# A change to a kernel

A Trainium2 kernel in raw Bass. Each change is traced through the code before it is run; then its result is given, and at the end why.

## The inputs

From the reference program:

~~~python
D_MODEL = 1024
BATCH = 1
SEQ = 1024
DEPTH = 1
DEC_BATCH = 8
DEC_SEQ = 1
PAST_LEN = 1024
PAGE_SIZE = 128
N_META = 16
BLOCK = 128
FOX_HEADS = 8
FOX_DH = 64
FOX_W = FOX_HEADS * FOX_DH
GLA_HEADS = 4
GLA_DK = 64
GLA_DV = 128
GLA_K = GLA_HEADS * GLA_DK
GLA_V = GLA_HEADS * GLA_DV
GLA_RANK = 16
GLA_TAU = 16.0
D_FF = ((-(-8 * D_MODEL // 3) + 255) // 256) * 256
LN_EPS = 1e-5
NORM_EPS = 1e-6
NEG_INF = -1e30
ALPHA = (2.0 * DEPTH) ** 0.25
BETA = (8.0 * DEPTH) ** -0.25
IN_SPLITS = (FOX_W, FOX_W, FOX_W, FOX_HEADS, GLA_K, GLA_K, GLA_V, GLA_V, GLA_RANK, D_MODEL, D_MODEL)
N_IN = sum(IN_SPLITS)
kernel_name = 'fox_gla_hybrid_step'
_drawn_inputs = setup_inputs
def setup_inputs(seed: int = 0) -> dict:
    key = jax.random.key(seed)
    ks = jax.random.split(key, 24)
    n_pages = PAST_LEN // PAGE_SIZE
    n_used = DEC_BATCH * n_pages
    n_pool = n_used + max(1, n_used // 4)
    nrm = lambda k, shape, s: jax.random.normal(k, shape, jnp.float32) * s
    page_table = jax.random.permutation(ks[5], n_pool)[:n_used].reshape(DEC_BATCH, n_pages).astype(jnp.int32)
    return {
        'x_prompt': nrm(ks[0], (BATCH, SEQ, D_MODEL), 1.0),
        'x_sample': nrm(ks[1], (DEC_BATCH, DEC_SEQ, D_MODEL), 1.0),
        'cache_k': nrm(ks[2], (DEPTH, n_pool, PAGE_SIZE, FOX_HEADS, FOX_DH), 1.0),
        'cache_v': nrm(ks[3], (DEPTH, n_pool, PAGE_SIZE, FOX_HEADS, FOX_DH), 1.0),
        'cache_lf': jax.nn.log_sigmoid(nrm(ks[4], (DEPTH, n_pool, PAGE_SIZE, FOX_HEADS), 1.0)),
        'state_gla': nrm(ks[6], (DEPTH, DEC_BATCH, GLA_HEADS, GLA_DK, GLA_DV), 1.0),
        'page_table': page_table,
        'meta': nrm(ks[7], (N_META, D_MODEL), 1.0),
        'w_in': nrm(ks[8], (DEPTH, D_MODEL, N_IN), D_MODEL ** -0.5),
        'b_f': nrm(ks[9], (DEPTH, FOX_HEADS), 0.1),
        'w_a2': nrm(ks[10], (DEPTH, GLA_RANK, GLA_K), GLA_RANK ** -0.5),
        'b_a': nrm(ks[11], (DEPTH, GLA_K), 0.1),
        'gla_norm_g': 1.0 + nrm(ks[12], (DEPTH, GLA_DV), 0.1),
        'w_pa': nrm(ks[13], (DEPTH, FOX_W, D_MODEL), FOX_W ** -0.5),
        'w_pb': nrm(ks[14], (DEPTH, GLA_V, D_MODEL), GLA_V ** -0.5),
        'w_o': nrm(ks[15], (DEPTH, D_MODEL, D_MODEL), D_MODEL ** -0.5 * BETA),
        'ln1_g': 1.0 + nrm(ks[16], (DEPTH, D_MODEL), 0.1),
        'ln1_b': nrm(ks[17], (DEPTH, D_MODEL), 0.05),
        'w_gate': nrm(ks[18], (DEPTH, D_MODEL, D_FF), D_MODEL ** -0.5),
        'w_up': nrm(ks[19], (DEPTH, D_MODEL, D_FF), D_MODEL ** -0.5),
        'w_down': nrm(ks[20], (DEPTH, D_FF, D_MODEL), D_FF ** -0.5 * BETA),
        'ln2_g': 1.0 + nrm(ks[21], (DEPTH, D_MODEL), 0.1),
        'ln2_b': nrm(ks[22], (DEPTH, D_MODEL), 0.05),
    }
def setup_inputs(seed=0):
    import zlib
    import numpy as np
    out = dict(_drawn_inputs(seed))
    spreads = {}
    factors = {'gla_norm_g': 3.72}
    for name, (base, spread) in spreads.items():
        noise = np.random.default_rng([zlib.crc32(name.encode()), seed]).standard_normal(out[name].shape)
        drawn = base * np.exp(spread * noise) if base else spread * noise
        out[name] = jnp.asarray(drawn.astype(out[name].dtype))
    for name, factor in factors.items():
        out[name] = (out[name] * factor).astype(out[name].dtype)
    return out
~~~

## The kernel

This version passes the check below. Parts that the changes do not touch are left out, as marked.

~~~python
from contextlib import ExitStack
import numpy as np
import concourse.bass as bass
from concourse import mybir
F32 = mybir.dt.float32
F32R = mybir.dt.float32r
BF16 = mybir.dt.bfloat16
I32 = mybir.dt.int32
ALU = mybir.AluOpType
ACT = mybir.ActivationFunctionType
AX = mybir.AxisListType.X
P = 128
D = 1024
KT = D // P
META, SEQ, NB = 16, 1024, 8
TP = META + SEQ
T = TP + NB
NT = 9
TAIL = TP - 8 * P
CHUNKS = [(0, 352), (352, 352), (704, 344)]
FH, DH = 8, 64
FW = FH * DH
GH, GDK, GDV = 4, 64, 128
GK, GV = GH * GDK, GH * GDV
RANK = 16
TAU = 16.0
DFF = 2816
PAGE, NPAGE = 128, 8
NPOOL = 80
ALPHA = 2.0 ** 0.25
NEG = -1e30
O_FA = 3 * FW
O_QB = O_FA + FH
O_KB = O_QB + GK
O_VB = O_KB + GK
O_RB = O_VB + GV
# ... lines 37 to 39 left out
RING = 3
PAN_QKV = 1
PAN_GLA = PAN_QKV + 12
# ... lines 43 to 65 left out
TILES = probability_tiles()
# ... lines 67 to 73 left out
class Banks:
    def __init__(self):
        self.n, self.at, self.per = [0] * 8, None, [0] * 8
    def loop(self, register, per):
        self.base, self.at, self.per = list(self.n), register, per
    def end(self, times):
        assert [a - b for a, b in zip(self.n, self.base)] == self.per, (self.n, self.base, self.per)
        self.n = [b + times * p for b, p in zip(self.base, self.per)]
        self.at, self.per = None, [0] * 8
    def before(self, b):
        return self.n[b] + (self.at * self.per[b] if self.at is not None and self.per[b] else 0)
    def after(self, b):
        return self.n[b] + 1 + (self.at * self.per[b] if self.at is not None and self.per[b] else 0)
# ... lines 87 to 91 left out
G_LG, G_KTURN, G_VTURN = [6, 7, 6], [6, 7, 6], [[7, 6, 7], [6, 7, 6]]
G_VB, G_OS = [6, 7, 6, 7], 6
GLA_PER = [9, 4, 8, 4, 9, 8, 15, 11]
FFN_PER = [5, 5, 5, 5, 5, 5, 3, 3]
# ... lines 96 to 101 stand in the diff
    es = ExitStack()
    with es:
        sems = {}
        def sem(name):
            if name not in sems:
                sems[name] = es.enter_context(nc.semaphore(name))
            return sems[name]
        bank_full = [sem(f"bank_full{b}") for b in range(8)]
        bank_free = [sem(f"bank_free{b}") for b in range(8)]
        raw_loaded = [sem(f"raw_loaded{s}") for s in range(RING)]
        psum = es.enter_context(nc.psum_tensor("psum", [P, 8, 512], F32))
        top = [-(-nc.sbuf_base // 32) * 32]
        def size(shape, dt):
            n = int(np.prod(shape[1:])) * (2 if dt == BF16 else 4)
            return -(-n // 32) * 32
# ... lines 117 to 120 left out
        def region(offset, limit):
            at = [offset]
            def put(name, shape, dt=F32):
                t = nc.alloc_sbuf_tensor_at(name, shape, dt, offset=at[0])
                at[0] += size(shape, dt)
                assert at[0] <= offset + limit, (name, at[0] - offset, limit)
                return t
            return put
# ... lines 129 to 140 left out
        pages = keep("pages", [1, NB * NPAGE], I32)
        eps = keep("eps", [P, 2])
        OHB = top[0]
        oh = keep("oh", [P, 8, T], F32R)
        OLB = top[0]
        ol = keep("ol", [P, 8, T], F32R)
        R1 = top[0]
        R1N = (nc.sbuf_usable_end - R1) // 32 * 32
        HALF = 4 * T * 4
        EARLY, WA = size([P, P], F32) + 3 * size([P, P], BF16), size([RANK, GK], F32)
        e = region(R1 + R1N - EARLY - WA, EARLY + WA)
        low = e("low", [P, P])
# ... lines 153 to 156 left out
        RE = R1 + R1N - EARLY - WA
        at_a = lambda: region(OHB + HALF, HALF)
        at_b = lambda: region(OLB + HALF, HALF)
# ... lines 160 to 165 left out
        alrT = c("alrT", [RANK, T])
        sq_tok, skv = c("sq_tok", [NB, FW]), c("skv", [32 + NB, FW])
        lfp = c("lfp", [P, NB, NPAGE, FH])
        svT = c("svT", [P, 4, NB])
        slf = c("slf", [NB, FH])
        C_AFTER = R1 + size([P, T], F32) + 3 * size([NB, FW], F32) + 128 + 32
        qh, ql, kh, kl = (a(x, [P, T], F32R) for x in ("qh", "ql", "kh", "kl"))
        cb, vh, vl = b("cb", [P, 2, TP]), b("vh", [P, T], F32R), b("vl", [P, T], F32R)
        vx, k_tok = c("vx", [P, NT, 3 * DH]), c("k_tok", [P, NT, P])
        pt, of = c("pt", [P, RING_P, SEG]), c("of", [P, 2, SEG])
        nmT = c("nmT", [2, 2, SEG], F32R)
# ... lines 177 to 190 stand in the diff
        sself = rest("sself", [NB, FH])
        onum = rest("onum", [P, 4, NB])
        gated = nc.alloc_sbuf_tensor_at("gated", [P, 4, T], F32, offset=R1 + R1N - WA - HALF)
        a, b, c = at_a(), at_b(), region(R1 + size([P, T], F32), R1N - WA - HALF - size([P, T], F32))
        qe, ke, go = a("qe", [P, T]), a("ke", [P, T]), a("go", [P, 2, T])
        gx, gy = b("gx", [P, T]), b("gy", [P, T])
        gsq = nc.alloc_sbuf_tensor_at("gsq", [P, 2, T], F32, offset=OLB + HALF)
# ... lines 198 to 203 left out
        wai, bai = c("wai", [RANK, P]), c("bai", [P, 1])
# ... lines 205 to 208 left out
        z = region(OHB, 16 * T * 4)
        hh, hl = z("hh", [P, 2, T], F32R), z("hl", [P, 2, T], F32R)
        sg, hf = z("sg", [P, 2, T]), z("hf", [P, 2, 352])
        ysq, yrst = z("ysq", [P, 2, KT, 352]), z("yrst", [P, T])
        yout = z("yout", [P, 2, D])
        negc_dram = nc.dram_tensor("negc_scratch", [FH, TP], F32, kind="Internal").ap()
        def bank(b):
            return psum[:, b, :]
        def wt(buf, slot, k):
            return buf[:, slot, k * P:(k + 1) * P]
        def f(ap):
# ... lines 220 to 235 stand in the diff
        def _(sp):
            def small(dst, src):
                sp.dma_start(dst, src, allow_slow_non_contiguous=True).then_inc(sem("params_loaded"), 16)
            def halves(slot, parts):
                for dst, src in parts:
                    sp.dma_start(dst, src).then_inc(raw_loaded[slot], 16)
            def columns(slot, w, col):
                src = w.rearrange("(k p) n -> p k n", p=P)
                dst = raw[:, slot, :].rearrange("p (k n) -> p k n", n=P)
                halves(slot, [(dst[:, 4 * m:4 * m + 4, :], src[:, 4 * m:4 * m + 4, bass.ds(col, P)])
                              for m in range(2)])
            def panel_free(p):
                if isinstance(p, int) and p < RING:
                    return
                sp.wait_ge(sem("panel_split"), p - RING + 1)
                if not isinstance(p, int):
                    apart(sp)
            for t in range(NT):
                rows = P if t < 8 else TAIL + NB
                if t == 0:
                    sp.dma_start(xstage[0:META, 0, :], IN["meta"]).then_inc(sem("x_loaded0"), 16)
# ... lines 257 to 266 left out
            sp.wait_ge(sem("narrow_zeroed"), 1)
# ... lines 268 to 285 left out
            sp.wait_ge(sem("negc_ready"), 1)
            sp.dma_start(negc_dram, negc[:, :]).then_inc(sem("negc_stored"), 16)
            sp.wait_ge(sem("negc_stored"), 16)
            sp.wait_ge(sem("negc_turned"), 1)
            spread(0)
            def page(n, p):
                at = n * NPAGE + p
                return sp.value_load(pages[0:1, at:at + 1], min_val=0, max_val=NPOOL - 1)
            sp.wait_ge(sem("params_loaded"), 16 * 9)
# ... lines 295 to 299 left out
            def store_pair(j):
                sp.wait_ge(sem("tok_ready"), 2 * j + 2)
# ... lines 302 to 308 left out
                for h in range(2):
                    sp.dma_start(o[0:8 * P, bass.ds(P * j + DH * h, DH)].rearrange("(t p) c -> p t c", p=P),
                                 vx[:, 0:8, 2 * DH * h:2 * DH * h + DH]).then_inc(sem("kv_stored"), 16)
                    sp.dma_start(o[8 * P:TP, bass.ds(P * j + DH * h, DH)],
                                 vx[0:TAIL, 8, 2 * DH * h:2 * DH * h + DH]).then_inc(sem("kv_stored"), 16)
            with sp.Fori(1, 4) as j:
                for m in range(3):
                    panel_free(PAN_QKV + 3 * j + m)
                    columns((1 + m) % RING, w_in, FW * m + P * j)
                store_pair(j - 1)
                sp.wait_ge(sem("scores_read"), NI * j)
# ... lines 320 to 348 stand in the diff
                panel_free(PAN_MERGE + 3 * m)
                columns(1, w_in, O_GA + P * m)
                panel_free(PAN_MERGE + 3 * m + 1)
                columns(2, w_in, O_GB + P * m)
                panel_free(PAN_MERGE + 3 * m + 2)
                dst = raw[:, 0, :].rearrange("p (k n) -> p k n", n=P)
                halves(0, [(dst[:, 4 * g:4 * g + 4, :],
                            IN[name][0].rearrange("(k p) n -> p k n", p=P)[:, :, bass.ds(P * m, P)])
                           for g, name in enumerate(["w_pa", "w_pb"])])
            with sp.Fori(0, KT) as m:
# ... lines 359 to 373 left out
        def _(pool):
# ... lines 375 to 405 left out
            def split(s, use, p):
                pool.wait_ge(raw_loaded[s], 32 * use)
                if not (isinstance(p, int) and p < RING):
                    pool.wait_ge(sem("panel_used"), p - RING + 1)
# ... lines 410 to 420 left out
        def _(pe):
            B = Banks()
            mm = nc.tensor.matmul
            def take(b):
                if isinstance(B.before(b), int) and B.before(b) == 0:
                    return
                pe.wait_ge(bank_free[b], B.before(b))
            def give(b, ins):
                ins.then_inc(bank_full[b], 1)
                B.use(b)
            def settled(b):
                pe.wait_ge(bank_free[b], B.before(b))
            def job(p, slot, banks, ks, xs, release=True, before_chunk=None, half=None, after=None):
                if p is not None:
                    pe.wait_ge(sem("panel_split"), p + 1)
                for c, (c0, cw) in enumerate(CHUNKS):
                    b = banks[c]
                    take(b)
                    if before_chunk is not None:
                        before_chunk(c)
                    out = psum[:, b, 0:cw]
                    for n, k in enumerate(ks):
                        w = (wt(wh, slot, k), wt(wl, slot, k))
                        x = [h[:, xs[1][n], c0:c0 + cw] for h in xs[0]]
                        first = mm(out, w[0], x[0], start=(n == 0), stop=False)
                        if release and c == 0 and n == 0:
                            first.then_inc(sem("panel_used"), 1)
                        mm(out, w[0], x[1], start=False, stop=False)
                        last = mm(out, w[1], x[0], start=False, stop=(n == len(ks) - 1))
                        if half is not None and n == 3:
                            half(c)
                    give(b, last)
                    if after is not None:
                        after(c)
            X8 = ((xh, xl), list(range(8)))
            ALL8 = list(range(8))
# ... lines 457 to 504 left out
            with pe.Fori(0, 4) as j:
                B.loop(j, PAIR_PER)
                p = PAN_QKV + 3 * j
                def scores(n, at=0):
# ... lines 509 to 513 left out
                    if nk > 2 * 512:
                        pe.wait_ge(sem("rows_ready"), GROUPS * j + sum(x <= at for x in ROWS_AT) + 1)
# ... lines 516 to 560 left out
                def mix(x):
                    k, l, h, t, c0, n, end = TILES[x]
# ... lines 563 to 599 left out
                        mix(x - LAG)
                for x in range(NTILE - LAG, NTILE):
                    mix(x)
# ... lines 603 to 615 stand in the diff
                      start=True, stop=True)
            give(2, last)
            take(3)
            pe.wait_ge(sem("dself_ready"), 2)
            pe.wait_ge(sem("lfs_ready"), 1)
# ... lines 621 to 627 stand in the diff
            take(4)
            pe.wait_ge(sem("mx_ready"), 1)
            last = nc.tensor.transpose(psum[0:64, 4, 0:P], mx[:, :, :].rearrange("q b h -> q (b h)"), ident[:, :])
            give(4, last)
            take(5)
            pe.wait_ge(sem("dmx_ready"), 1)
            last = mm(psum[:, 5, 0:64], ones[0:64, :], dmx[:, :], start=True, stop=True)
            give(5, last)
            take(6)
            pe.wait_ge(sem("sprobs_ready"), 2)
            last = mm(bank(6), ones[:, :], flat(ss), start=True, stop=True)
            give(6, last)
# ... lines 640 to 649 stand in the diff
                settled(n % 2)
                for m in range(4):
                    last = mm(psum[:, 7, m * NB + n:m * NB + n + 1], own_v[n % 2][:, m * P:(m + 1) * P],
                              ones[0:FH, 0:1], start=True, stop=True)
                return last
            for n in range(NB):
                sample_values(n)
# ... lines 657 to 679 stand in the diff
                for b in B3:
                    settled(b)
                turn((gvT,), G_VTURN[1], [(gvT,)])
                for b in range(8):
                    settled(b)
                def within(c):
                    n, b = width(c), 2 * (c % 2)
                    cols = slice(c * P, c * P + n)
                    take(b)
# ... lines 689 to 728 left out
                for h in range(2):
                    rows = slice(64 * h, 64 * h + 64)
                    for n in range(NB):
                        last = mm(psum[:, G_OS + h, n:n + 1], sst[rows, n, :],
                                  qe[rows, TP + n:TP + n + 1], start=True, stop=True)
                give(G_OS, last)
                for h in range(2):
                    for c, (c0, cw) in enumerate(CHUNKS):
                        b = (A3, B3)[h][c]
                        take(b)
                        if h == 0 and c == 0:
                            for q in (0, 2, 4, 5, 6):
# ... lines 741 to 747 stand in the diff
                job(p, 1, A3, ALL8, X8)
                job(p + 1, 2, B3, ALL8, X8)
                pe.wait_ge(sem("o_split"), 4)
                job(p + 2, 0, A3, [0, 1, 2, 3], ((oh, ol), [0, 1, 2, 3]))
                job(None, 0, B3, [4, 5, 6, 7], ((oh, ol), [4, 5, 6, 7]), release=False)
                B.end(KT)
            for m in range(KT):
                job(PAN_O + m, (PAN_O + m) % RING, (A3, B3)[m % 2], ALL8, ((oh, ol), ALL8),
                    before_chunk=(lambda c: pe.wait_ge(sem("mixed_split"), 2 * (c + 1))) if m == 0 else None)
            def norm_sums(tag):
                for c, (c0, cw) in enumerate(CHUNKS):
# ... lines 759 to 811 left out
        def _(act):
            B = Banks()
            do = nc.scalar.activation
            def filled(b):
                act.wait_ge(bank_full[b], B.after(b))
            def read(b, ins):
                ins.then_inc(bank_free[b], 1)
                B.use(b)
            def settled(b):
                act.wait_ge(bank_free[b], B.before(b))
            def skip(banks):
                for b in banks:
                    B.use(b)
# ... lines 825 to 848 left out
            act.dma_start(lf_out[0:8 * P, :].rearrange("(t p) h -> p t h", p=P), lf_tok[:, 0:8, :])\
                .then_inc(sem("lf_stored"), 16)
            act.dma_start(lf_out[8 * P:TP, :], lf_tok[0:TAIL, 8, :]).then_inc(sem("lf_stored"), 16)
            act.dma_start(OUT["lf_sample"][0, :, 0, :], slf[:, :]).then_inc(sem("lf_stored"), 16)
            with act.Fori(0, 4) as j:
# ... lines 854 to 886 left out
                act.sem_inc(sem("tok_ready"), 2)
# ... lines 888 to 907 left out
                B.end(4)
            act.wait_ge(sem("sv_ready"), 4)
            settled(6)
            act.dma_start(OUT["v_sample"][0, :, 0, :, :].rearrange("b h d -> b (h d)"), skv[32:32 + NB, :])\
                .then_inc(sem("skv_stored"), 16)
            act.dma_start(OUT["k_sample"][0, :, 0, :, :].rearrange("b h d -> b (h d)"), skv[0:NB, :])\
# ... lines 914 to 936 stand in the diff
                    filled(b)
                    do(gy[:, c0:c0 + cw], psum[:, b, 0:cw], ACT.Abs, bias=bai[:, 0:1])\
# ... lines 939 to 945 left out
                do(eg[:, :], gx[:, TP:T], ACT.Exp, scale=1.0 / TAU).then_inc(sem("eg_ready"), 1)
# ... lines 947 to 956 left out
                for g, b in enumerate(G_KTURN):
                    filled(b)
                    if g < 2:
                        ins = do(ke_tok[:, 4 * g:4 * g + 4, :], bank(b).rearrange("p (t c) -> p t c", t=4),
                                 ACT.Copy)
                    else:
                        ins = do(ke_tok[0:TAIL, 8, :], psum[0:TAIL, b, 0:P], ACT.Copy)
                    read(b, ins)
                def values_turned(v):
                    for g, b in enumerate(G_VTURN[v]):
                        filled(b)
                        cols = slice(v * P, (v + 1) * P)
                        if g < 2:
                            ins = do(vb_tok[:, 4 * g:4 * g + 4, cols],
                                     bank(b).rearrange("p (t c) -> p t c", t=4), ACT.Copy)
                        else:
                            do(vs_tok[:, cols], psum[0:NB, b, P:2 * P], ACT.Copy).then_inc(sem("vs_ready"), 1)
                            ins = do(vb_tok[0:TAIL, 8, cols], psum[0:TAIL, b, 0:P], ACT.Copy)
# ... lines 975 to 996 left out
                do(go[:, :, TP:T], src, ACT.Copy).then_inc(sem("go_ready"), 1)
# ... lines 998 to 1004 left out
                for hh_ in range(2):
                    rows = slice(64 * hh_, 64 * hh_ + 64)
                    act.dma_start(OUT["gla_sample"][0][:, bass.ds(2 * i + hh_, 1), :, :]
                                  .rearrange("b h d v -> d (b h) v"), sst[rows, :, :])\
                        .then_inc(sem("sst_stored"), 16)
                for h in range(2):
                    for c, (c0, cw) in enumerate(CHUNKS):
                        b = (A3, B3)[h][c]
                        filled(b)
                        read(b, do(gsq[:, h, c0:c0 + cw], psum[:, b, 0:cw], ACT.Ln, scale=1.0 / GDV,
                                   bias=eps[:, 0:1]))
                for h in range(2):
# ... lines 1017 to 1023 stand in the diff
            for h in range(GH):
                do(oh[:, 4 + h, :], gated[:, h, :], ACT.Copy).then_inc(sem("og_high"), 1)
            with act.Fori(0, KT) as m:
                B.loop(m, [2, 2, 2, 2, 2, 2, 0, 0])
                for c, (c0, cw) in enumerate(CHUNKS):
                    filled(A3[c])
                    if c == 0:
                        act.wait_ge(sem("o_split"), 4)
                    read(A3[c], do(mixed[:, bass.ds(m, 1), c0:c0 + cw], psum[:, A3[c]:A3[c] + 1, 0:cw],
# ... lines 1033 to 1045 left out
            def norm(tag, eps_col, gain, shift, high):
# ... lines 1047 to 1057 left out
                def root(c):
# ... lines 1059 to 1061 left out
                    ins = do(yrst[:, c0:c0 + cw], psum[:, b, 0:cw], ACT.Sqrt, scale=1.0 / D,
# ... lines 1063 to 1119 left out
            act.wait_ge(sem("lf_stored"), 48)
            act.wait_ge(sem("skv_stored"), 32)
        @block.vector
        def _(dve):
            B = Banks()
            ve = nc.vector
            def filled(b):
                dve.wait_ge(bank_full[b], B.after(b))
            def read(b, ins):
                ins.then_inc(bank_free[b], 1)
                B.use(b)
            def settled(b):
                dve.wait_ge(bank_free[b], B.before(b))
            def skip(banks):
                for b in banks:
                    B.use(b)
            chain = [0]
            def link(ins):
                chain[0] += 1
                ins.then_inc(sem("dve_steps"), 1)
# ... lines 1140 to 1162 left out
            ve.tensor_copy(slf[:, :], psum[0:NB, 3, NT * FH:(NT + 1) * FH]).then_inc(sem("slf_ready"), 1)
# ... lines 1164 to 1170 left out
            dve.sem_inc(sem("negc_turned"), 1)
            dve.sem_inc(sem("o_read"), 1)
            with dve.Fori(0, 4) as j:
# ... lines 1174 to 1184 left out
                ve.tensor_copy(nck[:, :, :], negc_tok[:, :, bass.ds(2 * j, 2)]).then_inc(sem("nck_ready"), 1)
# ... lines 1186 to 1217 left out
                for g, b in enumerate(K_TURN):
                    filled(b)
                    if g < 2:
                        ins = ve.tensor_copy(k_tok[:, 4 * g:4 * g + 4, :],
                                             bank(b).rearrange("p (t c) -> p t c", t=4))
                    else:
# ... lines 1224 to 1227 left out
                        ins = ve.tensor_copy(k_tok[0:TAIL, 8, :], psum[0:TAIL, b, 0:P])
# ... lines 1229 to 1239 left out
                def outputs_low(k):
# ... lines 1241 to 1244 left out
                    ve.tensor_tensor(ol[rows, bass.ds(j, 1), cols], of[rows, k % 2:k % 2 + 1, 0:n],
                                     f(oh[rows, bass.ds(j, 1), cols]), ALU.subtract).then_inc(sem("ol_ready"), 1)
# ... lines 1247 to 1257 left out
                    outputs(k)
                    outputs_low(k)
# ... lines 1260 to 1266 stand in the diff
            def diagonal(src, n):
                ve.tensor_tensor(dself[:, :, :], src[:, :].unsqueeze(1).to_broadcast([NB, NB, FH]),
                                 ident[0:NB, 0:NB].unsqueeze(2).to_broadcast([NB, NB, FH]), ALU.mult)\
                    .then_inc(sem("dself_ready"), 1)
                dve.wait_ge(sem("dself_ready"), n)
# ... lines 1272 to 1280 stand in the diff
                    .then_inc(sem("kv_used"), 1)
            dve.wait_ge(sem("lf_loaded"), 16 * NB * NPAGE)
            link(ve.memset(lfs[:, :, :, :], 0.0))
            for p in reversed(range(NPAGE - 1)):
# ... lines 1285 to 1290 stand in the diff
            diagonal(slf, 2)
            filled(3)
            whole = ss[:, :, :, :].rearrange("q b p h -> q (b p h)")
            read(3, ve.tensor_tensor(whole, whole, bank(3), ALU.add))
            settled(3)
            link(ve.tensor_reduce(mx[:, :, :], ss[:, :, :, :].rearrange("q b p h -> q b h p"), AX, ALU.max))
# ... lines 1297 to 1299 left out
            settled(4)
# ... lines 1301 to 1306 left out
            ve.tensor_tensor(ss[:, :, :, :], ss[:, :, :, :],
                             mbc[:, :, :].unsqueeze(2).to_broadcast([P, NB, NPAGE, FH]), ALU.subtract)\
                .then_inc(sem("sdiff_ready"), 1)
            filled(6)
            read(6, ve.tensor_reduce(den[:, :, :], bank(6).rearrange("q (b p h) -> q b h p", b=NB, p=NPAGE),
                                     AX, ALU.add))
            settled(6)
            dve.wait_ge(sem("sprobs_ready"), 2)
            link(ve.tensor_tensor(den[:, :, :], den[:, :, :], spr[:, :, :], ALU.add))
            link(ve.reciprocal(den[:, :, :], den[:, :, :]))
# ... lines 1317 to 1323 stand in the diff
                                         ident[0:FH, 0:FH].unsqueeze(2).to_broadcast([FH, FH, DH]), ALU.mult))
            dve.wait_ge(sem("svT_ready"), 4)
            filled(7)
            for hh_ in range(2):
# ... lines 1328 to 1335 left out
                else:
                    read(7, ve.tensor_tensor(o, po, o, ALU.add))
                    settled(7)
                link(ve.tensor_tensor(o, o, dd, ALU.mult))
            link(ve.tensor_copy(oh[:, 0:4, TP:T], onum[:, :, :]))
            ve.tensor_tensor(ol[:, 0:4, TP:T], onum[:, :, :], f(oh[:, 0:4, TP:T]), ALU.subtract)\
# ... lines 1342 to 1360 stand in the diff
                    dve.wait_ge(sem("gy_abs"), 3 * i + c + 1)
                    read(b, ve.tensor_scalar(gx[:, c0:c0 + cw], psum[:, b, 0:cw], bai[:, 0:1], 0.0,
                                             ALU.add, ALU.min))
                settled(6)
                settled(7)
# ... lines 1366 to 1400 left out
                for c in range(NT):
# ... lines 1402 to 1409 left out
                    for h in range(2):
                        rows = slice(64 * h, 64 * h + 64)
                        ins = ve.tensor_scalar(kvs[rows, :], psum[rows, 6 + par, h * P:(h + 1) * P],
# ... lines 1413 to 1415 left out
                        else:
                            ins.then_inc(sem("kvs_half"), 1)
                    settled(6 + par)
                    dve.wait_ge(sem("kvs_half"), NT * i + c + 1)
                    if c == 0:
                        ins = ve.tensor_copy(stt[:, :], kvs[:, :])
                    else:
                        ins = ve.scalar_tensor_tensor(out=stt[:, :], in0=stt[:, :], scalar=gl[:, 0, c:c + 1],
                                                      in1=kvs[:, :], op0=ALU.mult, op1=ALU.add)
                    ins.then_inc(sem("state_ready"), 1)
# ... lines 1426 to 1428 left out
                    if c < NT - 1:
                        if c > 0:
                            dve.wait_ge(bank_full[4 + (c - 1) % 2], B.before(4 + (c - 1) % 2))
                        for h in range(2):
                            rows = slice(64 * h, 64 * h + 64)
                            ins = ve.tensor_scalar(stp[rows, (c + 1) % 2, h, :], stt[rows, :],
                                                   gl[rows, 2, c + 1:c + 2], None, ALU.mult)
                            if h == 1:
                                ins.then_inc(sem("stp_ready"), 1)
                            else:
                                ins.then_inc(sem("stp_half"), 1)
                skip([4 + (NT - 1) % 2])
                dve.wait_ge(sem("sst_faded"), i + 1)
                for m in range(4):
                    b = G_VB[m]
                    filled(b)
                    for q in range(2):
                        n = 2 * m + q
                        for h in range(2):
                            rows = slice(64 * h, 64 * h + 64)
                            ins = ve.scalar_tensor_tensor(
# ... lines 1450 to 1454 left out
                            else:
                                ins.then_inc(sem("sst_part"), 1)
# ... lines 1457 to 1459 left out
                ve.sem_inc(sem("sst_ready"), NB)
                skip([G_OS] + A3 + B3)
                dve.wait_ge(sem("go_ready"), 10 * i + 10)
                for h in range(2):
                    dve.wait_ge(sem("root_ready"), 2 * i + h + 1)
                    step(ve.tensor_tensor(go[:, h, :], go[:, h, :], gsq[:, h, :], ALU.mult))
                    g1 = gated[:, bass.ds(2 * i + h, 1), :]
                    ve.scalar_tensor_tensor(out=g1, in0=go[:, h:h + 1, :], scalar=gng[:, 0:1], in1=g1,
                                            op0=ALU.mult, op1=ALU.mult).then_inc(sem("gated_ready"), 1)
# ... lines 1469 to 1478 stand in the diff
                    .then_inc(sem("o_split"), 1)
            with dve.Fori(0, KT) as m:
                B.loop(m, [2, 2, 2, 2, 2, 2, 0, 0])
                skip(A3 + B3)
                for c, (c0, cw) in enumerate(CHUNKS):
                    b = A3[c]
                    filled(b)
                    mx_ = mixed[:, bass.ds(m, 1), c0:c0 + cw]
                    read(b, ve.tensor_tensor(mx_, mx_, psum[:, b:b + 1, 0:cw], ALU.mult))
                for c, (c0, cw) in enumerate(CHUNKS):
# ... lines 1489 to 1506 left out
            for m in range(KT):
                for c, (c0, cw) in enumerate(CHUNKS):
# ... lines 1509 to 1519 left out
                    if m == 0:
                        ins = ve.tensor_copy(ysum[:, cols], y)
                    else:
                        dve.wait_ge(sem("ysum_part"), n - 3)
                        ins = ve.tensor_tensor(ysum[:, cols], ysum[:, cols], y, ALU.add)
                    ins.then_inc(sem("ln1_sum") if m == KT - 1 else sem("ysum_part"), 1)
            def norm(tag, low_too):
# ... lines 1527 to 1534 left out
                def deviations(c):
# ... lines 1536 to 1544 left out
                    dve.sem_inc(bank_free[b], 1)
# ... lines 1546 to 1575 left out
            with dve.Fori(0, FGROUPS) as g:
                B.loop(g, FFN_PER)
                for u in range(2):
                    skip(A3)
                    for c, (c0, cw) in enumerate(CHUNKS):
# ... lines 1581 to 1589 left out
                        dve.sem_inc(bank_free[b], 1)
# ... lines 1591 to 1616 left out
def kernel(**inputs):
# ... lines 1618 to 1621 left out
    arrays, ins, outs = {}, {}, {}
    for name in inputs:
        a = _np.ascontiguousarray(inputs[name])
        arrays[f"in_{name}"] = a
        ins[name] = nc.dram_tensor(f"in_{name}", a.shape, mybir.dt.from_np(a.dtype), kind="ExternalInput").ap()
    for name, shape in _OUTS:
        outs[name] = nc.dram_tensor(f"out_{name}", shape, F32, kind="ExternalOutput").ap()
# ... lines 1629 to 1631 left out
~~~

## The check

Each version is built for the chip and then run in the instruction-level simulator with its race detector on. The run must end, and the outputs must be finite and agree with the reference within bounds. A version can fail by a data race, a semaphore race, a deadlock, NaN or inf, wrong values, a read of memory that it has not written, or a refusal by the build. The simulator fills memory that was never written with NaN and refuses most reads of bytes that still belong to an earlier tile.

## Change 1, to the kernel above

~~~diff
--- before.py
+++ after.py
@@ -96,6 +96,9 @@
 MEAN_BANKS, SQ_BANKS = [6, 7, 6], [7, 6, 7]
 A3, B3 = [0, 1, 2], [3, 4, 5]
 OUT_BANKS = [6, 7, 0, 1, 2, 3, 4, 5]
+GATE_BANKS = [[2, 3, 4], [5, 6, 7]] * 2
+GLA_COLUMNS = [O_RB + P * m for m in range(GH)] \
+    + [c for i in range(2) for c in (O_QB + P * i, O_KB + P * i, O_VB + 2 * P * i, O_VB + 2 * P * i + P)]
 SILU = ACT.Silu
 KV_STORES = 6
 def build(nc, IN, OUT):
@@ -177,14 +180,16 @@
         nmax, nms = c("nmax", [P, NI]), c("nms", [P, NI, 2], F32R)
         negc_tok, nck = c("negc_tok", [P, NT, FH]), c("nck", [P, NT, 2])
         lf_tok = c("lf_tok", [P, NT, FH])
-        a, b, c = at_a(), at_b(), region(C_AFTER, RE - C_AFTER)
-        kv = [a("kv0", [P, NPAGE, FW]), b("kv1", [P, NPAGE, FW]), c("kv2", [P, NPAGE, FW])]
+        GE = R1 + R1N - WA - HALF
+        a, b, c = at_a(), at_b(), region(C_AFTER, GE - C_AFTER - 2048 - 32 * 80)
+        kv = [a("kv0", [P, NPAGE, FW]), b("kv1", [P, NPAGE, FW])]
+        later_rows = c("later_rows", [P, P])
         ss = c("ss", [P, NB, NPAGE, FH])
-        lfs = nc.alloc_sbuf_tensor_at("lfs", [P, NB, NPAGE, FH], F32, offset=RE - 2048 - 32 * 80)
-        rest = region(RE - 32 * 80, 32 * 80)
-        sqk = nc.alloc_sbuf_tensor_at("sqk", [NB, FW], F32, offset=RE - 2048 - 32 * 80)
+        lfs = nc.alloc_sbuf_tensor_at("lfs", [P, NB, NPAGE, FH], F32, offset=GE - 2048 - 32 * 80)
+        rest = region(GE - 32 * 80, 32 * 80)
+        sqk = nc.alloc_sbuf_tensor_at("sqk", [NB, FW], F32, offset=GE - 2048 - 32 * 80)
         own_v = [nc.alloc_sbuf_tensor_at(f"own_v{x}", [FH, FW], F32, offset=o)
-                 for x, o in enumerate([RE - 2048 - 32 * 80, R1 + size([P, T], F32) + 2 * size([NB, FW], F32)])]
+                 for x, o in enumerate([GE - 2048 - 32 * 80, R1 + size([P, T], F32) + 2 * size([NB, FW], F32)])]
         dself, sbc, mbc = rest("dself", [NB, NB, FH]), rest("sbc", [P, NB, FH]), rest("mbc", [P, NB, FH])
         mx, mcol, dmx = rest("mx", [P, NB, FH]), rest("mcol", [64, 1]), rest("dmx", [64, 64])
         den, spr = rest("den", [P, NB, FH]), rest("spr", [P, NB, FH])
@@ -220,16 +225,6 @@
             return ap.bitcast(F32)
         def apart(engine):
             engine.sem_inc(sem(f"apart_{str(engine.engine).split('.')[-1]}"), 1)
-        def fill(engine, n, pages_of):
-            cache = IN["cache_k"][0] if n < NB else IN["cache_v"][0]
-            if n >= 3:
-                engine.wait_ge(sem("kv_used"), n - 2)
-            for p in pages_of:
-                at = (n % NB) * NPAGE + p
-                r = engine.value_load(pages[0:1, at:at + 1], min_val=0, max_val=NPOOL - 1)
-                engine.dma_start(kv[n % 3][:, p, :],
-                                 cache[bass.ds(r, 1), :, :, :].rearrange("a k h d -> (a k) (h d)"))\
-                    .then_inc(sem(f"kv_loaded{n % 3}"), 16)
         w_in = IN["w_in"][0]
         block = es.enter_context(nc.Block())
         @block.sync
@@ -320,29 +315,35 @@
                 apart(sp)
                 spread(j)
             store_pair(3)
+            for m in range(5):
+                panel_free(PAN_GLA + m)
+                columns((PAN_GLA + m) % RING, w_in, GLA_COLUMNS[m])
             sp.wait_ge(sem("o_done"), 1)
             sp.wait_ge(sem("kv_stored"), KV_STORES * 16 * 4)
+            def fill(n):
+                cache = IN["cache_k"][0] if n < NB else IN["cache_v"][0]
+                if n >= 2:
+                    sp.wait_ge(sem("kv_used"), n - 1)
+                for p in range(NPAGE):
+                    sp.dma_start(kv[n % 2][:, p, :],
+                                 cache[bass.ds(page(n % NB, p), 1), :, :, :].rearrange("a k h d -> (a k) (h d)"))\
+                        .then_inc(sem(f"kv_loaded{n % 2}"), 16)
+            def gla_panel(m):
+                panel_free(PAN_GLA + m)
+                columns((PAN_GLA + m) % RING, w_in, GLA_COLUMNS[m])
             for n in range(2 * NB):
-                fill(sp, n, range(0, NPAGE, 2))
+                fill(n)
+                if n in (1, 3, 5):
+                    gla_panel(5 + n // 2)
             def state_load(i):
                 for hh_ in range(2):
                     sp.dma_start(sst[64 * hh_:64 * hh_ + 64, :, :],
                                  IN["state_gla"][0][:, bass.ds(2 * i + hh_, 1), :, :]
                                  .rearrange("b h d v -> d (b h) v")).then_inc(sem("sst_loaded"), 16)
-            def gla_panels(i):
-                for m, col in enumerate([O_RB + 2 * P * i, O_RB + 2 * P * i + P, O_QB + P * i, O_KB + P * i,
-                                         O_VB + 2 * P * i, O_VB + 2 * P * i + P]):
-                    panel_free(PAN_GLA + 6 * i + m)
-                    columns((1 + m) % RING, w_in, col)
-            for m, col in enumerate([O_RB, O_RB + P, O_QB]):
-                panel_free(PAN_GLA + m)
-                columns((1 + m) % RING, w_in, col)
             sp.wait_ge(sem("samples_done"), 1)
             state_load(0)
-            for m, col in enumerate([O_KB, O_VB, O_VB + P]):
-                panel_free(PAN_GLA + 3 + m)
-                columns((1 + m) % RING, w_in, col)
-            gla_panels(1)
+            for m in range(8, len(GLA_COLUMNS)):
+                gla_panel(m)
             sp.wait_ge(sem("sst_stored"), 32)
             state_load(1)
             def merge_panels(m):
@@ -603,13 +604,19 @@
                 pe.wait_ge(sem("scores_read"), NI * (j + 1))
                 B.end(4)
             pe.wait_ge(sem("o_read"), 4 * GROUPS + 1)
-            for n in range(NB):
+            def spread_query(n):
                 b = n % 2
                 take(b)
-                settled(6)
                 last = mm(bank(b), ident[0:NB, n:n + 1].to_broadcast([NB, P]), sq_tok[:, :], start=True,
                           stop=True)
                 give(b, last)
+            for b in range(8):
+                settled(b)
+            spread_query(0)
+            spread_query(1)
+            for m in range(GH):
+                job(PAN_GLA + m, (PAN_GLA + m) % RING, GATE_BANKS[m], ALL8, X8, before_chunk=lambda c:
+                    spread_query(2 + (3 * m + c) // 2) if (3 * m + c) % 2 else None)
             take(2)
             pe.wait_ge(sem("dself_ready"), 1)
             last = mm(psum[:, 2, 0:64], ones[0:NB, :], dself[:, :, :].rearrange("a b h -> a (b h)"),
@@ -621,7 +628,7 @@
             pe.wait_ge(sem("lf_loaded"), 16 * NB * NPAGE)
             flat = lambda t: t[:, :, :, :].rearrange("q b p h -> q (b p h)")
             mm(bank(3), ones[:, :], flat(lfs), start=True, stop=False)
-            mm(bank(3), low[:, :], flat(lfp), start=False, stop=False)
+            mm(bank(3), later_rows[:, :], flat(lfp), start=False, stop=False)
             last = mm(psum[:, 3, :].rearrange("q (b p h) -> q b p h", b=NB, p=NPAGE), ones[0:NB, :],
                       dself[:, :, :].unsqueeze(2).to_broadcast([NB, NB, NPAGE, FH]), start=False, stop=True)
             give(3, last)
@@ -640,10 +647,10 @@
             take(7)
             def sample_values(n):
                 f_, b = NB + n, n % 2
-                pe.wait_ge(sem(f"kv_loaded{f_ % 3}"), 16 * NPAGE * (f_ // 3 + 1))
+                pe.wait_ge(sem(f"kv_loaded{f_ % 2}"), 16 * NPAGE * (f_ // 2 + 1))
                 take(b)
                 for p in range(NPAGE):
-                    last = mm(psum[0:FH, b, :], ss[:, n, p, :], kv[f_ % 3][:, p, :], start=(p == 0),
+                    last = mm(psum[0:FH, b, :], ss[:, n, p, :], kv[f_ % 2][:, p, :], start=(p == 0),
                               stop=(p == NPAGE - 1))
                 give(b, last)
             def sample_outputs(n):
@@ -657,23 +664,25 @@
                 if n > 0:
                     sample_outputs(n - 1)
             give(7, sample_outputs(NB - 1))
-            with pe.Fori(0, 2) as i:
-                B.loop(i, GLA_PER)
-                p = PAN_GLA + 6 * i
-                job(p, 1, A3, ALL8, X8)
-                job(p + 1, 2, B3, ALL8, X8)
-                pe.wait_ge(sem("wai_ready"), 2 * i + 2)
-                for c, (c0, cw) in enumerate(CHUNKS):
-                    take(G_LG[c])
-                    last = mm(psum[:, G_LG[c], 0:cw], wai[:, :], alrT[:, c0:c0 + cw], start=True, stop=True)
-                    give(G_LG[c], last)
-                job(p + 2, 0, A3, ALL8, X8)
-                job(p + 3, 1, B3, ALL8, X8)
-                job(p + 4, 2, A3, ALL8, X8)
+            for i in range(2):
+                p = PAN_GLA + GH + 4 * i
+                def gate_logits():
+                    pe.wait_ge(sem("wai_ready"), 2 * i + 2)
+                    for c, (c0, cw) in enumerate(CHUNKS):
+                        take(G_LG[c])
+                        last = mm(psum[:, G_LG[c], 0:cw], wai[:, :], alrT[:, c0:c0 + cw], start=True, stop=True)
+                        give(G_LG[c], last)
+                if i == 0:
+                    gate_logits()
+                job(p, p % RING, A3, ALL8, X8)
+                if i == 1:
+                    gate_logits()
+                job(p + 1, (p + 1) % RING, B3, ALL8, X8)
+                job(p + 2, (p + 2) % RING, A3, ALL8, X8)
                 for b in B3:
                     settled(b)
                 turn((ke,), G_KTURN, [])
-                job(p + 5, 0, B3, ALL8, X8)
+                job(p + 3, (p + 3) % RING, B3, ALL8, X8)
                 for b in A3:
                     settled(b)
                 turn((gvT,), G_VTURN[0], [(gvT,)])
@@ -741,7 +750,6 @@
                                 settled(q)
                         last = mm(psum[:, b, 0:cw], ones[:, :], gsq[:, h, c0:c0 + cw], start=True, stop=True)
                         give(b, last)
-                B.end(2)
             with pe.Fori(0, KT) as m:
                 B.loop(m, [2, 2, 2, 2, 2, 2, 0, 0])
                 p = PAN_MERGE + 3 * m
@@ -914,23 +922,19 @@
                 .then_inc(sem("skv_stored"), 16)
             act.wait_ge(sem("o_done"), 1)
             act.wait_ge(sem("kv_stored"), KV_STORES * 16 * 4)
-            for n in range(NB + 3):
-                fill(act, n, range(1, NPAGE, 2))
-            skip([n % 2 for n in range(NB)] + [2, 3, 4, 5])
+            skip([n % 2 for n in range(NB)])
+            for m in range(GH):
+                for c, (c0, cw) in enumerate(CHUNKS):
+                    b = GATE_BANKS[m][c]
+                    filled(b)
+                    read(b, do(gated[:, m, c0:c0 + cw], psum[:, b, 0:cw], SILU))
+            skip([2, 3, 4, 5])
             act.wait_ge(sem("sdiff_ready"), 2)
             do(spr[:, :, :], spr[:, :, :], ACT.Exp).then_inc(sem("sprobs_ready"), 1)
             do(ss[:, :, :, :], ss[:, :, :, :], ACT.Exp).then_inc(sem("sprobs_ready"), 1)
-            for n in range(NB + 3, 2 * NB):
-                fill(act, n, range(1, NPAGE, 2))
             skip([6, 7] + [n % 2 for n in range(NB)])
             act.wait_ge(sem("samples_done"), 1)
-            with act.Fori(0, 2) as i:
-                B.loop(i, GLA_PER)
-                for h, banks in enumerate((A3, B3)):
-                    for c, (c0, cw) in enumerate(CHUNKS):
-                        b = banks[c]
-                        filled(b)
-                        read(b, do(gated[:, bass.ds(2 * i + h, 1), c0:c0 + cw], psum[:, b:b + 1, 0:cw], SILU))
+            for i in range(2):
                 act.wait_ge(sem("wai_ready"), 2 * i + 2)
                 for c, b in enumerate(G_LG):
                     c0, cw = CHUNKS[c]
@@ -1017,7 +1021,6 @@
                     for b in (A3, B3)[h]:
                         settled(b)
                     do(gsq[:, h, :], gsq[:, h, :], ACT.Exp, scale=-0.5).then_inc(sem("root_ready"), 1)
-                B.end(2)
             act.wait_ge(sem("stt_stored"), 64)
             act.wait_ge(sem("sst_stored"), 64)
             act.wait_ge(sem("gated_ready"), 4)
@@ -1260,7 +1263,7 @@
                 dve.wait_ge(sem("kv_stored"), KV_STORES * 16 * (j + 1))
                 B.end(4)
             dve.wait_ge(sem("ol_ready"), 4 * GROUPS)
-            dve.sem_inc(sem("o_done"), 1)
+            ve.tensor_copy(later_rows[:, :], low[:, :]).then_inc(sem("o_done"), 1)
             dve.wait_ge(sem("stok"), 8)
             link(ve.tensor_tensor(sqk[:, :], sq_tok[:, :], skv[0:NB, :], ALU.mult))
             link(ve.tensor_reduce(sself[:, :], sqk[:, :].rearrange("b (h d) -> b h d", d=DH), AX, ALU.add))
@@ -1272,9 +1275,9 @@
             diagonal(sself, 1)
             for n in range(NB):
                 b = n % 2
-                dve.wait_ge(sem(f"kv_loaded{n % 3}"), 16 * NPAGE * (n // 3 + 1))
+                dve.wait_ge(sem(f"kv_loaded{n % 2}"), 16 * NPAGE * (n // 2 + 1))
                 filled(b)
-                k = kv[n % 3][:, :, :]
+                k = kv[n % 2][:, :, :]
                 read(b, ve.tensor_tensor(k, k, bank(b).unsqueeze(1).to_broadcast([P, NPAGE, FW]), ALU.mult))
                 settled(b)
                 ve.tensor_reduce(ss[:, n, :, :], k.rearrange("q p (h d) -> q p h d", d=DH), AX, ALU.add)\
@@ -1285,6 +1288,8 @@
                 link(ve.tensor_tensor(lfs[:, :, p, :], lfs[:, :, p + 1, :], lfp[:, :, p + 1, :], ALU.add))
             ve.sem_inc(sem("lfs_ready"), 1)
             dve.wait_ge(sem("kv_used"), NB)
+            for m in range(GH):
+                skip(GATE_BANKS[m])
             filled(2)
             read(2, ve.tensor_copy(sbc[:, :, :], psum[:, 2, 0:64].rearrange("q (b h) -> q b h", b=NB)))
             settled(2)
@@ -1317,7 +1322,7 @@
             for n in range(NB):
                 b = n % 2
                 filled(b)
-                if n < NB - 3:
+                if n < NB - 2:
                     dve.sem_inc(sem("kv_used"), 1)
                 read(b, ve.tensor_tensor(own_v[b][:, :].rearrange("h (g d) -> h g d", d=DH),
                                          psum[0:FH, b, :].rearrange("h (g d) -> h g d", d=DH),
@@ -1342,19 +1347,16 @@
                 .then_inc(sem("samples_done"), 1)
             dve.wait_ge(sem("samples_done"), 1)
             dve.wait_ge(sem("skv_stored"), 32)
+            steps = [0]
+            def step(ins):
+                steps[0] += 1
+                ins.then_inc(sem("gla_steps"), 1)
+                dve.wait_ge(sem("gla_steps"), steps[0])
             link(ve.memset(stp[:, :, :, :], 0.0))
-            with dve.Fori(0, 2) as i:
-                B.loop(i, GLA_PER)
-                steps = [0]
-                PER = 27
-                def step(ins, n=None):
-                    steps[0] += 1
-                    ins.then_inc(sem("gla_steps"), 1)
-                    dve.wait_ge(sem("gla_steps"), PER * i + steps[0])
+            for i in range(2):
                 ve.tensor_copy(wai[:, :], wa2[:, bass.ds(P * i, P)]).then_inc(sem("wai_ready"), 1)
                 ve.tensor_copy(bai[:, :], bac[:, bass.ds(i, 1)]).then_inc(sem("wai_ready"), 1)
                 dve.wait_ge(sem("wai_ready"), 2 * i + 2)
-                skip(A3 + B3)
                 for c, b in enumerate(G_LG):
                     c0, cw = CHUNKS[c]
                     filled(b)
@@ -1469,10 +1471,6 @@
                 dve.wait_ge(sem("gated_ready"), 2 * i + 2)
                 dve.wait_ge(sem("stt_stored"), 32 * i + 32)
                 dve.wait_ge(sem("sst_stored"), 32 * i + 32)
-                while steps[0] < PER:
-                    steps[0] += 1
-                    ve.sem_inc(sem("gla_steps"), 1)
-                B.end(2)
             for h in range(GH):
                 dve.wait_ge(sem("og_high"), h + 1)
                 ve.tensor_tensor(ol[:, 4 + h, :], gated[:, h, :], f(oh[:, 4 + h, :]), ALU.subtract)\
~~~

### Trace

**1. Hunks in order.**
- Constants: `GATE_BANKS` (2,3,4 / 5,6,7, twice) and `GLA_COLUMNS` (4 gate, then Q,K,V,V per i, 12 in all).
- SBUF: `kv` has 2 slots; new `later_rows` [128,128]; `lfs`, `sqk`, `own_v[0]`, `rest` end at `GE`, not `RE`.
- `fill` leaves the shared scope. SP alone fills, with 8 DMAs per use, and loads GLA panels 0–4 before `o_done`, 5–7 between fills, 8–11 after `samples_done`.
- PE: queries 2–7 sit between gate chunks; `low` becomes `later_rows`; the GLA loop is unrolled, with logits after Q for i=1.
- ACT: fills go, four SILU gates come in, loop unrolled.
- DVE: copy into `later_rows`, skips, `NB - 2`, unrolled loop, running `gla_steps`.

**2. Space.** T=1048, so HALF=16768 B. WA=1024 and EARLY=512+768=1280. `C_AFTER`=R1+4192+6144+160=R1+10496. The old `kv2`+`ss` ended at R1+28928. `ss` and `lfs` are live together, so 28928 ≤ R1N-2304-4608, which gives R1N ≥ 35840. The new end of `ss` is R1+10496+512+2048=R1+13056. It must be at most GE-4608 = R1+R1N-22400, so R1N ≥ 35456 is needed. At least 384 B remain. `kv0`/`kv1` are 16384 B inside 16768 B halves. This closes.

**3. Does early `gated` hit live bytes?** It spans [GE, R1+R1N-WA). `low` and the EARLY masks are inside. DVE does `ve.tensor_copy(later_rows[:, :], low[:, :]).then_inc(sem("o_done"), 1)`, an engine-attached increment, and ACT waits `o_done` before any SILU. `ss`, `lfs`, `rest`, `skv`, `sq_tok`, `lfp` and `svT` all lie below GE, and `wa2`'s WA space lies above. The sample phase's only printed use of `low` now names `later_rows`. It closes for the printed readers.

**4. Pair-phase leftovers.** `later_rows` starts at C_AFTER and the moved `rest` is below GE, where pair buffers such as `vx` and `k_tok` were. DVE has waited `kv_stored` at 6·16·4 and `ol_ready` at `4 * GROUPS`, so the stores and the output matmuls are over. `lf_tok` is read by ACT DMAs whose printed wait (`lf_stored`, 48) is at the end. Can `gated` cover it unordered? The old `gated` had the same address, and no wait removed between `o_done` and `samples_done` concerned `lf_stored`: only `kv_used` waits left. The move therefore removes no ordering for that pair. `lf_tok` follows `vx` (6912), `k_tok` (4608), `pt`, `of` and more. Its exact offset depends on left-out lines.

**5. Who orders `later_rows` for PE?** PE waits `lfs_ready`. DVE raises that after waiting on `kv_loaded`, whose DMAs SP issued after `o_done`. The chain copy → o_done → SP → DMA → DVE → lfs_ready → PE is complete. The operand is F32 in SBUF, as `low` was.

**6. Two kv slots.** Fill n waits `kv_used >= n-1`. n=2: 1, score 0 reduced. n=8: 7, score 6 reduced (slot 0). n=9: 8. n=10: 9, raised after `filled(0)` for value 0, so its eight matmuls are complete. DVE raises 8+6=14 and fill 15 waits 14. Loads: n=0 waits 128, n=2 waits 256, n=15 waits 16·8·8=1024, and eight fills of slot 1 give 1024. The next fill of a slot starts only after its consumer, so no partial count can be borrowed. `page` is in SP scope and follows the `params_loaded` wait.

**7. Query indices.** 3m+c odd: 1,3,5,7,9,11 give queries 2,3,4,5,6,7. Each alternates bank 0/1 with `take`. `settled(6)` per query is replaced by settling all eight banks once; `B.before(6)` was constant in the old loop.

**8. Panels: can SP's new order deadlock?** Split p waits `panel_used >= p-2`; whether panel 0 increments it is in left-out lines. Take the stricter reading, that panel p-2 must have started.
- m=3 (panel 16) needs split 13, hence panel 11 started. m=4 needs split 14, hence 12 started. Both are in pair 3 and precede `o_done`.
- m=5, after fill 1, needs split 15, so gate 0 (13) started: after queries 0 and 1 only.
- m=6, after fill 3, needs split 16, so gate 1 started. Before it come query 2 (bank 0 freed by n=0) and query 3 (bank 1 freed by n=1); fills 0 and 1 suffice.
- m=7, after fill 5, needs split 17, so gate 2 started. Query 4 needs n=2 done, and bank 2 needs ACT's read of gate 0; ACT waits `o_done` and `kv_stored`.
- Query 7 needs n=5, already filled.
- m=8 needs gate 3 started. m=9, 10, 11 need panels 17, 18, 19 started, while panels 17–20 are already loaded.
No cycle appears.

**9. Slots and columns.** PAN_GLA=13. Gates use slots 1,2,0,1; i=0 uses 2,0,1,2 for panels 17–20; i=1 uses 0,1,2,0 for 21–24. The merge at 25 keeps slot 1. The columns give Q,K,V,V for each i, matching jobs p..p+3. The total of 12 panels is kept.

**10. Bank counts.** PE gives banks 0/1 four queries each and banks 2–7 two gate uses each, then banks 2,3,4,5,6. ACT skips the queries, reads the gates, then skips 2–5. DVE reads the queries, skips the gates, then `filled(2)`. All three agree per bank. For bank 2, gate 2's `take` follows ACT's read of gate 0, and the `sbc` matmul's `take` follows gate 2's read, so increments by ACT and DVE are ordered. In GLA, PE drops one A3 and one B3 job, ACT drops those reads, and DVE drops `skip(A3 + B3)`.

**11. PSUM conflict between gates and queries?** Queries live in 0/1 and gates in 2–7. ACT reads bank 2 while DVE reads bank 0, and PE rewrites a bank only after `bank_free`. The Trainium skill's PSUM page makes a collision per bank × quadrant, and no bank has two engines at once.

**12. Logits after Q for i=1.** The Q job takes 0,1,2, last read by ACT's Ln for h=0. Those reads need nothing from i=1. Logits on 6,7,6 then wait `wai_ready` 4. ACT and DVE handle logits first and DVE reads Q afterwards, while Q sits in other banks, so this does not block.

**13. `gla_steps`.** The wait was 27·i + k with padding; it is now the running total, matching one increment per `step`. The printed waits on it are DVE's only; left-out lines may hold others. `wai_ready`, `gated_ready`, `go_ready` and `kvs_half` formulas hold with integer i. `gated` is read by DVE after `root_ready`, which ACT raises after the SILUs.

**14. Values.** The gate for head m is stored at `gated[:, m, ...]` from column `O_RB + P*m`, the same placement as 2i+h. `x` in `xh`/`xl` was also read later than this before.

**15. Weighing.** No printed line yields a failure. The riskiest new access is ACT's early SILU into `gated` over `low`, closed by the `later_rows` copy carrying `o_done`. What is left is hidden Pool work, register use by 128 page loads on SP, and `lf_tok`. The forecast is a pass.

Verdict before the run: it passes the check (chance of passing: 79 in 100).

### Result

The version failed with a data race.

~~~text
RaceCondition: Single-core race (core 0)
WRITE(gated_120) without proper synchronization with prior op READ(lf_tok_101) that updates lf_stored to 32, but this WRITE only waited on lf_stored >= 0. The prior op is SDMA packets on HWDGE queue of Activation (qActDynamicHW) engines 0,1,2,3,4,5,6,7,8,9,10,11,12,13,14,15 (#1 on engine 0).
Prior Instruction I-7527 : ACT DMACopy out=[dt.float32@out_lf_prompt_set+8192:[[8, 16], [1, 8]]] in=[dt.float32@lf_tok_101_set+64:[[72, 16], [1, 8]]] queue=qActDynamicHW mode=Copy oob_is_err=True cce_op=AluOpType.bypass single_packet=False ant_dge_precooked=True  update:S[lf_stored]+=16
Current Instruction I-7890 : ACT Activation wait:S[bank_full6]>=12 out=[dt.float32@gated_120_set+3496:[[4192, 128], [1, 352]]] in=[dt.float32@psum_set+3072:[[4096, 128], [1, 352]], 0, 1, 0] func=ActivationFunctionType.Silu  update:S[bank_free6]++1
~~~

## Trying a fix

ACT's SILU writes `gated` while the second `lf_out` store may still read `lf_tok`. Offset 3496 is 3·1048+352: gate 3, chunk 1, bank 6. That store raises `lf_stored` to 32; its wait at 48 comes only at the end. Before the change, ACT issued odd-page fills after these stores. Within each ring a later packet's write follows an earlier packet's read, so `kv_loaded`, then `samples_done`, ordered the old SILUs. The change removed those fills and moved the SILUs ahead of `samples_done`; step 4 overlooked the ring order. The two `skv` stores lost the same cover before `state_load(0)`; `sst` likely overlaps `skv`. ACT must wait for both semaphores' totals, 48 and 32, before the first gate, which also precedes `samples_done`.

~~~diff
--- before.py
+++ after.py
@@ -923,4 +923,6 @@
             act.wait_ge(sem("o_done"), 1)
             act.wait_ge(sem("kv_stored"), KV_STORES * 16 * 4)
+            act.wait_ge(sem("lf_stored"), 48)
+            act.wait_ge(sem("skv_stored"), 32)
             skip([n % 2 for n in range(NB)])
             for m in range(GH):
~~~

All three `lf_stored` increments and both `skv_stored` increments come from DMAs that ACT issued earlier, so full totals prove the reads over and neither wait can block on later work. The SILUs follow in ACT order, and `samples_done` follows through `sprobs_ready`, which covers `state_load(0)`. Bank counts and space stay the same. The remaining risk is another overlap or order hidden in left-out lines that the first race masked; a pass is more likely. Chance of passing: 82 in 100.

The patched version passed the check.

The run confirms that the race is gone; the patched version was not run on a chip. The `lf_stored` wait cures the fault. The `skv_stored` wait adds order that no run showed to be needed: "`sst` likely overlaps `skv`" guesses at left-out lines, so "must wait for both semaphores' totals" is proven for neither that wait nor that pair. The early gates stay, but can start only after all five stores.

## Why change 1 failed

The deciding rule comes from the Trainium skill's DMA page: when a later descriptor of one engine's queue completes, an earlier one has finished reading. Before the change, the full counts of ACT's own fills, which run on all 16 engines as the reported store does, carried that proof to the SILU. A wait for all three stores, 3·16, replaces it. On a chip a late store could send gate values to `lf_prompt`; the long gap makes that improbable, and it was not run.

The trace in hindsight. Step 4 went wrong. It asked the right question, whether `gated` could cover `lf_tok` unordered, and closed it with "The move therefore removes no ordering for that pair". It looked only for removed waits that name `lf_stored`, and assumed that no other mechanism had ordered the pair. The new path from SP's fills shows nothing about ACT's queue.

Step 3 checked live buffers against `gated` and omitted `lf_tok`, so its "It closes for the printed readers" is false: the store that reads `lf_tok` is printed. Step 15 left `lf_tok` as a remaining doubt, yet forecast a pass; it called the SILU over `low` the riskiest new access, closed by the `later_rows` copy, and missed this reader. The byte sums of step 2 recount correctly.

The patched version puts back an order for that reader by waiting on the stores themselves, so it no longer depends on which DMAs follow them on ACT's queue.

To carry over. When a change moves a write earlier or moves DMAs off a queue, check each outstanding DMA that reads the overwritten bytes: its order may have come from the completion of later DMAs on that same queue, on each engine that the earlier DMA used, not from a wait on its own semaphore.
